# A change to a kernel

A Trainium2 kernel in raw Bass. Each change is traced through the code before it is run; then its result is given, and at the end why.

## The inputs

From the reference program:

~~~python
D_MODEL = 1024
BATCH = 1
SEQ = 1024
DEPTH = 1
GRID_W = 64
D_MIX = D_MODEL
D_ATTN = D_MIX // 2
D_FOUR = D_MIX - D_ATTN
N_HEADS_A = 8
HEAD_DIM = D_ATTN // N_HEADS_A
WIN_H = 8
WIN_W = 16
N_FOUR_GROUPS = 8
FOUR_GROUP_DIM = D_FOUR // N_FOUR_GROUPS
D_PROJ = 3 * D_ATTN + D_FOUR
N_EXPERT_GROUPS = 4
EXPERTS_PER_GROUP = 8
N_EXPERTS = N_EXPERT_GROUPS * EXPERTS_PER_GROUP
TOP_K_FINE = 2
D_EXPERT = D_MODEL // 4
RMS_EPS = 1e-6
kernel_name = "hymba_natten_fnet_hiermoe_encoder"
_drawn_inputs = setup_inputs
def setup_inputs(seed: int = 0) -> dict:
    key = jax.random.key(seed)
    ks = jax.random.split(key, 18)
    f32 = jnp.float32
    nrm = lambda k, shape, s: jax.random.normal(k, shape, f32) * s
    gain = lambda k, shape: 1.0 + 0.05 * jax.random.normal(k, shape, f32)
    return {
        "x": jax.random.normal(ks[0], (BATCH, SEQ, D_MODEL), f32),
        "norm_mix": gain(ks[1], (DEPTH, D_MODEL)),
        "w_in": nrm(ks[2], (DEPTH, D_MODEL, D_PROJ), D_MODEL ** -0.5),
        "rpb": nrm(ks[3], (DEPTH, N_HEADS_A, 2 * WIN_H - 1, 2 * WIN_W - 1), 0.5),
        "w_four": nrm(ks[4], (DEPTH, N_FOUR_GROUPS, FOUR_GROUP_DIM, FOUR_GROUP_DIM), FOUR_GROUP_DIM ** -0.5),
        "b_four": nrm(ks[5], (DEPTH, D_FOUR), 0.02),
        "g_attn_out": gain(ks[6], (DEPTH, D_ATTN)),
        "g_four_out": gain(ks[7], (DEPTH, D_FOUR)),
        "w_out": nrm(ks[8], (DEPTH, D_MIX, D_MODEL), D_MIX ** -0.5),
        "norm_moe": gain(ks[9], (DEPTH, D_MODEL)),
        "w_router_coarse": nrm(ks[10], (DEPTH, D_MODEL, N_EXPERT_GROUPS), D_MODEL ** -0.5),
        "b_router_coarse": nrm(ks[11], (DEPTH, N_EXPERT_GROUPS), 0.01),
        "w_router_fine": nrm(ks[12], (DEPTH, D_MODEL, N_EXPERTS), D_MODEL ** -0.5),
        "b_router_fine": nrm(ks[13], (DEPTH, N_EXPERTS), 0.01),
        "w_gate": nrm(ks[14], (DEPTH, N_EXPERTS, D_MODEL, D_EXPERT), D_MODEL ** -0.5),
        "w_up": nrm(ks[15], (DEPTH, N_EXPERTS, D_MODEL, D_EXPERT), D_MODEL ** -0.5),
        "w_down": nrm(ks[16], (DEPTH, N_EXPERTS, D_EXPERT, D_MODEL), D_EXPERT ** -0.5),
        "norm_final": gain(ks[17], (D_MODEL,)),
    }
def setup_inputs(seed=0):
    import zlib
    import numpy as np
    out = dict(_drawn_inputs(seed))
    spreads = {}
    factors = {'b_router_coarse': 13.188, 'b_router_fine': 4.128}
    for name, (base, spread) in spreads.items():
        noise = np.random.default_rng([zlib.crc32(name.encode()), seed]).standard_normal(out[name].shape)
        drawn = base * np.exp(spread * noise) if base else spread * noise
        out[name] = __import__('jax').numpy.asarray(drawn.astype(out[name].dtype))
    for name, factor in factors.items():
        out[name] = (out[name] * factor).astype(out[name].dtype)
    return out
~~~

## The kernel

This version passes the check below. Parts that the changes do not touch are left out, as marked.

~~~python
import concourse.bass as bass
import concourse.mybir as mybir
import numpy as np
from contextlib import ExitStack
P = 128
T, D = 1024, 1024
NT, KD = T // P, D // P
GRID_W, ROWS = 64, 16
HEADS, DH = 8, 64
WIN_H, WIN_W = 8, 16
DM = 512
NC = DM // P
QR, QC = 8, 16
KR, KC = 12, 32
NK = KR * KC
COL_BASE = (0, 8, 24, 32)
RPB_R, RPB_C = 2 * WIN_H - 1, 2 * WIN_W - 1
FG = 8
HALF = T // 2
NG, NF = 4, 32
EPG = NF // NG
FE = 256
CAP = P
BLOCKS = T // CAP
SLOTS = BLOCKS * NF * CAP
RING = 3
USES = [(NF - r + RING - 1) // RING for r in range(RING)]
SKIP = 1 << 20
EPS = 1e-6
BIG = 1e30
RPB_PAD = 160
RPB_N = HEADS * RPB_R * RPB_C
Z0 = (RPB_R // 2 - 4) * RPB_C - 1
G_LEN = (HEADS - 1) * RPB_R * RPB_C + (KR - 1 + RPB_R // 2) * RPB_C + (KC - 1) + RPB_C // 2 - Z0 + 1
C_ID, C_TRI, C_CC, C_SC = 0, 128, 256, 384
C_IOTA, C_IOTAM, C_GRP, C_SLOT, C_IOTA4, C_ALT = 512, 544, 576, 608, 640, 644
C_N = 648
S_SLOT, S_ROW, S_TILE = 0, P, P + 1
S_N = P + 1 + 2 * NT
# ... lines 40 to 77 left out
def build(nc, io, out):
    f32, f32r, bf16 = mybir.dt.float32, mybir.dt.float32r, mybir.dt.bfloat16
    i32, u32 = mybir.dt.int32, mybir.dt.uint32
    ALU, ACT, AX = mybir.AluOpType, mybir.ActivationFunctionType, mybir.AxisListType
    v_dram = nc.dram_tensor("v_rows", (T, DM), f32).ap()
    rpb_dram = nc.dram_tensor("rpb_padded", (1, RPB_N + 2 * RPB_PAD), f32)
    hn_dram = nc.dram_tensor("hn_rows", (T, D), f32).ap()
    slot_dram = nc.dram_tensor("slot_table", (SLOTS, 2), u32).ap()
    y_dram = nc.dram_tensor("y_rows", (2 * T, D), f32).ap()
# ... lines 87 to 96 left out
    BASE = 16512
    def at(name, kb, shape, dtype=f32):
        return nc.alloc_sbuf_tensor_at(name, shape, dtype, offset=BASE + int(kb * 32) * 32)
    def sem(name):
        return ctx.enter_context(nc.semaphore(name))
    with ctx:
        small = at("small", 0, [P, C_N])
        ident = small[:, C_ID:C_ID + P]
# ... lines 105 to 137 left out
        yT = at("yT", 52, [P, NC, T])
# ... lines 139 to 150 left out
        oT = at("oT", 148, [P, NC, T])
# ... lines 152 to 155 left out
        mT_hi = at("mT_hi", 68, [P, KD, T], f32r)
        mT_lo = at("mT_lo", 100, [P, KD, T], f32r)
        h = at("h", 36, [P, NT, D])
        x_res = at("x_res", 132, [P, 4, 512])
        hn = at("hn", 140, [P, 2, D])
        junk_h = at("junk_h", 148, [P, D])
        g_moe = at("g_moe", 152, [P, D])
        w_r = at("w_r", 156, [P, KD, NG + NF])
        b_r = at("b_r", 207.6, [P, NG + NF])
        fill = at("fill", 158, [P, 512], u32)
        hT = at("hT", 165, [P, 2, KD, P])
        lg = at("lg", 191, [P, NT, NG + NF])
        c_d = at("c_d", 192.2, [P, NT, NG])
        c_e = at("c_e", 192.4, [P, NT, NG])
        c_eq = at("c_eq", 192.6, [P, NT, NG])
        c_cand = at("c_cand", 192.8, [P, NT, NG])
        r8 = at("r8", 193, [P, 12, NT])
        f_m = at("f_m", 176, [P, NT, NF])
        f_eq = at("f_eq", 177, [P, NT, NF])
        f_cand = at("f_cand", 178, [P, NT, NF])
        oh1 = at("oh1", 197, [P, NT, NF])
# ... lines 177 to 215 left out
        bank = [ctx.enter_context(nc.psum_tensor(f"bank{i}", [P, 512], f32)) for i in range(8)]
# ... lines 217 to 220 left out
        HALVES, ONES, WBD_ZERO, ZEROS, ODD_ZERO, TRI = 1, 2, 3, 4, 5, 7
# ... lines 222 to 229 left out
        bm_set, s_done, s_shift, p_set, p_tr, pT_act, pT_dve, pv_done = (
            sem(n) for n in ("bm_set", "s_done", "s_shift", "p_set", "p_tr", "pT_act", "pT_dve", "pv_done"))
        o_inv, o_normed, o_sq, o_rs, o_scaled, o_tr, oT_set = (
            sem(n) for n in ("o_inv", "o_normed", "o_sq", "o_rs", "o_scaled", "o_tr", "oT_set"))
        wo_loaded = [sem(f"wo_loaded{i}") for i in range(3)]
        wo_gained, wo_hi_set, wo_lo_set, m_hi_set, m_lo_set, wo_done, h_part, h_set = (
            sem(n) for n in ("wo_gained", "wo_hi_set", "wo_lo_set", "m_hi_set", "m_lo_set", "wo_done", "h_part", "h_set"))
        xr_loaded = [sem(f"xr_loaded{i}") for i in range(4)]
        gmoe_in, router_in, filled = (sem(n) for n in ("gmoe_in", "router_in", "filled"))
        h_sq, h_rs, hn_set, h_tr, hT_set, r_done = (sem(n) for n in ("h_sq", "h_rs", "hn_set", "h_tr", "hT_set", "r_done"))
        hn_stored = [sem(f"hn_stored{i}") for i in range(2)]
        rt, c_sub, c_exp, d_sub, d_exp, oh_set, rank_done, slots_set, vals_set, slots_scattered = (
            sem(n) for n in ("rt", "c_sub", "c_exp", "d_sub", "d_exp", "oh_set", "rank_done", "slots_set", "vals_set", "slots_scattered"))
        slots_loaded, xg_zero, most_set, gu_half, amid_done, amid_set = (
            sem(n) for n in ("slots_loaded", "xg_zero", "most_set", "gu_half", "amid_done", "amid_set"))
        f_ssum, hT_set_act = (sem(n) for n in ("f_ssum", "hT_set_act"))
        slotc_in, sel_set, in_slot_set, table_done, table_set = (
            sem(n) for n in ("slotc_in", "sel_set", "in_slot_set", "table_done", "table_set"))
        gu_loaded = [sem(f"gu_loaded{i}") for i in range(RING)]
# ... lines 249 to 260 left out
        CHUNKS = [("u", 3 * DM), ("u", 3 * DM + 256), ("q", 0), ("q", 256), ("k", DM), ("k", DM + 256),
                  ("v", 2 * DM), ("v", 2 * DM + 256)]
        GROUPS = []
# ... lines 264 to 270 left out
        CHUNK_END = [sum(x[0] <= w for x in GROUPS) for w in range(len(CHUNKS))]
        BY_ACT = [g for g, (_, kind, _, half) in enumerate(GROUPS) if kind in "qk" or (kind == "u" and half == 1)]
        BY_DVE = [g for g in range(len(GROUPS)) if g not in BY_ACT]
        def u_group(c, half):
            return GROUPS.index((c // 2, "u", c % 2, half))
        def x_bank(t, j):
            return bank[4 + 2 * (t % 2) + j]
        def wait_evacuated(eng, g):
            if g in BY_ACT:
                eng.wait_ge(evac_act, BY_ACT.index(g) + 1)
            else:
                eng.wait_ge(evac_dve, BY_DVE.index(g) + 1)
        QT = [(a, b) for a in range(2) for b in range(4)]
        M = len(QT) * HEADS
        def wait_pT(eng, m):
            eng.wait_ge(pT_dve if m % 2 else pT_act, m // 2 + 1)
        def three(pe, dst, hi, lo, rhi, rlo, first, last):
            pe.matmul(dst, hi, rhi, start=first, stop=False)
            pe.matmul(dst, hi, rlo, start=False, stop=False)
            return pe.matmul(dst, lo, rhi, start=False, stop=last)
        def chunk_c(w):
            return CHUNKS[w][1]
        def slot(p, k, d):
            return (p + d) % 2, k + (p + d) // 2
        def ge(eng, which, value):
            if not isinstance(value, int) or value > 0:
                eng.wait_ge(which, value)
        def ring_at(l, b):
            return l % RING, USES[l % RING] * b + l // RING
        def expert_pass(eng, step, b):
            def peeled(l):
                step(l, l, NF * b + l, NF // 2 * b + l // 2, l % 2, lambda d: ring_at(l + d, b))
# ... lines 303 to 306 left out
                    def ring(d):
                        place, uses = ring_at(4 + u + d, b)
                        return place, uses + 2 * i
# ... lines 310 to 312 left out
        def all_blocks(eng, step, before=None):
            expert_pass(eng, step, 0)
            eng.wait_ge(most_set, 1)
            over = eng.value_load(most_i[0:1, 0:1])
            with eng.If(over > CAP):
                if before:
                    before()
                with eng.Fori(1, BLOCKS) as b:
                    expert_pass(eng, step, b)
            with eng.Else():
                eng.nop()
            eng.nop()
        @block.sync
        def _(sp):
            sp.dma_start(small[:], io["c_small"]).then_inc(consts_in, 16)
            sp.dma_start(slot_c[:], io["c_slots"]).then_inc(slotc_in, 16)
            for t in range(NT):
# ... lines 330 to 333 left out
                if t == 0:
                    for k, name in ((0, "norm_mix"), (8, "g_attn_out"), (12, "g_four_out"), (16, "b_four")):
                        src = io[name].rearrange("o (k p) -> (o k) p", p=P)
                        sp.dma_start(rows20[k:k + src.shape[0], :], src).then_inc(consts_in, 16)
            sp.wait_ge(init_set, WBD_ZERO)
            for g in range(FG):
# ... lines 340 to 362 left out
            for g in range(4):
                for j in range(4):
                    for lo_b, hi_b in ((0, 3), (1, 2)):
# ... lines 366 to 368 left out
                        dst = vk[32 * j:32 * j + 32, 4 * g + lo_b:4 * g + hi_b + 1:hi_b - lo_b, :]
                        sp.dma_start(dst, src).then_inc(vk_in, 16)
            sp.wait_ge(rpb_mid, 48)
            for i in range(QR):
                src = bass.AP(rpb_dram, RPB_PAD + Z0 - RPB_C * i - (QC - 1), [[1, QC], [1, G_LEN]])
                sp.dma_start(bias_g[QC * i:QC * i + QC, :], src).then_inc(bias_in, 16)
            sp.dma_start(mask[:].rearrange("p a b -> p (a b)"), io["c_mask"]).then_inc(bias_in, 16)
            sp.wait_ge(f_rs, 1)
            def load_wo(i):
                n, c = i // KD, i % KD
                if i >= 3:
                    sp.wait_ge(wo_lo_set, i - 2)
                sp.dma_start(wo_raw[:, i % 3, :], w_out[:, c, 512 * n:512 * n + 512]).then_inc(wo_loaded[i % 3], 16)
            def load_xr(i):
                n, t = i // NT, i % NT
                if i >= 4:
                    sp.wait_ge(h_part, i - 3)
                sp.dma_start(x_res[:, i % 4, :], x_rows[:, t, 512 * n:512 * n + 512]).then_inc(xr_loaded[i % 4], 16)
# ... lines 387 to 394 left out
            sp.dma_start(g_moe[:], io["norm_moe"].partition_broadcast(P).rearrange("p o n -> p (o n)")).then_inc(gmoe_in, 16)
            sp.dma_start(w_r[:, :, 0:NG], io["w_router_coarse"].rearrange("o (k p) n -> p (o k) n", p=P)).then_inc(router_in, 16)
            sp.dma_start(w_r[:, :, NG:], io["w_router_fine"].rearrange("o (k p) n -> p (o k) n", p=P)).then_inc(router_in, 16)
            sp.dma_start(b_r[:, 0:NG], io["b_router_coarse"].partition_broadcast(P).rearrange("p o n -> p (o n)")).then_inc(router_in, 16)
            sp.dma_start(b_r[:, NG:], io["b_router_fine"].partition_broadcast(P).rearrange("p o n -> p (o n)")).then_inc(router_in, 16)
            def store_hn(t):
                sp.wait_ge(hn_set, t + 1)
                sp.dma_start(hn_rows[:, t, :], hn[:, t % 2, :]).then_inc(hn_stored[t % 2], 16)
# ... lines 403 to 412 left out
            def one(ap, e):
                return ap[:, bass.ds(e, 1), :, :].rearrange("p o k n -> p (o k) n")
            def load_expert(e, r, split, gathers=0):
                if split is not None:
                    sp.wait_ge(gu_hi_set, 2 * split)
                    sp.wait_ge(gu_lo_set, 2 * split)
                sp.dma_start(gu_raw[r][:, :, 0, :], one(w_gate, e)).then_inc(gu_loaded[r], 16)
                sp.dma_start(gu_raw[r][:, :, 1, :], one(w_up, e)).then_inc(gu_loaded[r], 16)
                if split is not None:
                    sp.wait_ge(dn_hi_set, split)
                    sp.wait_ge(dn_lo_set, split)
                if gathers:
                    sp.wait_ge(idxx_set, gathers)
                sp.dma_start(dn_raw[r][:], one(w_down, e)).then_inc(dn_loaded[r], 16)
            def load_rest(b):
                with sp.Fori(1, NF // RING) as i:
                    for r in range(RING):
                        load_expert(RING * i + r, r, NF * b + RING * i + r - RING + 1)
                for l in range(NF // RING * RING, NF):
                    load_expert(l, l % RING, NF * b + l - RING + 1)
            load_expert(0, 0, None)
            load_expert(1, 1, None)
            sp.wait_ge(r_done, NT)
            sp.wait_ge(filled, 16)
            load_expert(2, 2, None, gathers=2)
# ... lines 438 to 468 left out
        def _(act):
            def split_w_hi(w):
                act.wait_ge(w_gained, w + 1)
                if w >= 2:
                    act.wait_ge(proj_done, CHUNK_END[w - 2])
                act.activation(w_hi[:, w % 2, :, :], w_raw[:, w % 2, :, :], ACT.Copy).then_inc(w_hi_set, 1)
            def x_square(t):
                act.wait_ge(x_loaded[t], 16)
                if t:
                    act.wait_ge(x_sq, t)
                act.activation(junk_x[:],
                               x_in[:, t, :], ACT.Square, accum_out=ss_x[:, t:t + 1]).then_inc(x_sq, 1)
# ... lines 481 to 483 left out
            for t in range(NT):
                if t + 2 < NT:
                    x_square(t + 2)
                for j in range(2):
                    act.wait_ge(x_tr, 2 * t + j + 1)
                    act.activation(xT_hi[:, 4 * j:4 * j + 4, t * P:(t + 1) * P], x_bank(t, j)[:, :].rearrange("p (k n) -> p k n", n=P),
                                   ACT.Copy).then_inc(x_hi, 1)
                if t == 3:
                    split_w_hi(0)
            split_w_hi(1)
            for g, (w, kind, s, half) in enumerate(GROUPS):
                if g in BY_ACT:
# ... lines 496 to 498 left out
                    if kind == "u":
                        if c >= 2:
                            wait_evacuated(act, u_group(c - 2, 0))
                        act.activation(u_top[:, c % 2, :], src, ACT.Copy).then_inc(evac_act, 1)
                    elif kind == "q":
                        dst = qT[:, c, 512 * half:512 * half + 512].rearrange("p (b i w) -> p i b w", b=4, i=QR)[:, :, :, ::-1]
                        act.activation(dst, src.rearrange("p (i b w) -> p i b w", i=QR, b=4), ACT.Copy, scale=-DH ** -0.5).then_inc(evac_act, 1)
                    else:
                        act.activation(kT[:, c, 512 * half:512 * half + 512], src, ACT.Copy).then_inc(evac_act, 1)
                last_of_chunk = g + 1 == len(GROUPS) or GROUPS[g + 1][0] != w
                if last_of_chunk and w + 2 < len(CHUNKS):
                    split_w_hi(w + 2)
                if g == 8:
                    act.wait_ge(m_done, 2)
                    for i in range(2):
                        act.activation(m_chan[:, i, :, :].rearrange("p c n -> p (c n)"), bank[6 + i][:, :], ACT.Copy).then_inc(m_set, 1)
            for i in range(4):
                act.wait_ge(f1_done, i + 1)
                act.activation(a_even[:, i, :], bank[4 + i][:, :], ACT.Copy).then_inc(f1_act, 1)
            act.wait_ge(amid_done, 1)
            act.activation(a_mid[:], bank[0][0:1, :], ACT.Copy).then_inc(amid_set, 1)
            def y_square(c):
                act.wait_ge(f2_dve, c + 1)
                act.activation(y_sq[:, c, :], yT[:, c, :], ACT.Square).then_inc(y_squared, 1)
            for c in range(NC):
                act.wait_ge(f2_done, 2 * c + 1)
# ... lines 525 to 531 left out
            def o_square(q):
                act.wait_ge(o_normed, q + 1)
                if q:
                    act.wait_ge(o_scaled, q)
                act.activation(junk_o[:], o_sb[:, q % 2, :], ACT.Square, accum_out=ss_o[:, q:q + 1]).then_inc(o_sq, 1)
            def o_scale(q):
                act.wait_ge(o_rs, q + 1)
                act.wait_ge(o_sq, q + 1)
                act.activation(o_sb[:, q % 2, :], o_sb[:, q % 2, :], ACT.Copy, scale=ss_o[:, q:q + 1]).then_inc(o_scaled, 1)
            def o_place(q):
                a, b = QT[q]
                act.wait_ge(o_tr, q + 1)
                dst = oT[:].rearrange("p c (r w) -> p c r w", w=GRID_W)[:, :, QR * a:QR * a + QR, QC * b:QC * b + QC]
                act.activation(dst, bank[7][:, :].rearrange("p (c r w) -> p c r w", c=NC, w=QC)[:, :, :, ::-1], ACT.Copy).then_inc(oT_set, 1)
            def split_wo_hi(i):
                n, c = i // KD, i % KD
                act.wait_ge(wo_gained, i + 1)
                act.activation(wo_hi[n][:, c, :], wo_raw[:, i % 3, :], ACT.Copy).then_inc(wo_hi_set, 1)
            def pT_copy(m):
                act.wait_ge(p_tr, m + 1)
                if m >= 2:
                    act.wait_ge(pv_done, m - 1)
                act.activation(pT[:, m % 2, :], bank[3 + m % 2][:, 0:NK], ACT.Copy).then_inc(pT_act, 1)
            for m in range(M):
                q, hd = m // HEADS, m % HEADS
# ... lines 557 to 567 left out
                if q:
                    if hd == 3:
                        o_square(q - 1)
                    if hd == 4:
                        o_scale(q - 1)
                    if hd == 7:
                        o_place(q - 1)
                if m >= 14 and m % 6 == 2 and (m - 14) // 6 < KD:
                    split_wo_hi((m - 14) // 6)
            o_square(7)
            o_scale(7)
            o_place(7)
            for t in range(NT):
                for j, src in ((0, oT), (1, yT)):
                    act.wait_ge(oT_set, 8)
                    act.activation(mT_hi[:, 4 * j:4 * j + 4, t * P:(t + 1) * P], src[:, :, t * P:(t + 1) * P], ACT.Copy).then_inc(m_hi_set, 1)
            for i in range(KD, 2 * KD):
                split_wo_hi(i)
            for t in range(NT + 1):
                if t < NT:
                    act.wait_ge(h_set, NT + t + 1)
                    act.activation(junk_h[:], h[:, t, :], ACT.Square, accum_out=ss_h[:, t:t + 1]).then_inc(h_sq, 1)
                if t >= 1:
                    u = t - 1
                    act.wait_ge(h_tr, 2 * u + 1)
                    if u >= 2:
                        act.wait_ge(r_done, u - 1)
                    act.activation(hT[:, u % 2, 0:4, :].rearrange("p k n -> p (k n)"), bank[4][:, :], ACT.Copy).then_inc(hT_set_act, 1)
            def gu_hi_half(r, j):
                act.activation(gu_hi[:, 4 * j:4 * j + 4, :], gu_raw[r][:, 4 * j:4 * j + 4, :, :].rearrange("p k a n -> p k (a n)"),
                               ACT.Copy).then_inc(gu_hi_set, 1)
            def dn_high(n1, p1, r, uses):
                act.wait_ge(dn_loaded[r], 16 * (uses + 1))
                ge(act, dn_done, n1 - 1)
                act.activation(dn_hi[:, p1, :, :], dn_raw[r][:], ACT.Copy).then_inc(dn_hi_set, 1)
            def first_splits(n1, r, uses):
                act.wait_ge(gu_loaded[r], 32 * (uses + 1))
                ge(act, gu_done, n1)
                gu_hi_half(r, 0)
                gu_hi_half(r, 1)
                dn_high(n1, 0, r, uses)
            def xgT_high(n1):
                act.wait_ge(xg_tr, n1 + 1)
                act.wait_ge(gu_done, n1) if not isinstance(n1, int) or n1 > 0 else None
                act.activation(xgT_hi[:, 0:4, :].rearrange("p k n -> p (k n)"), bank[2][:, :], ACT.Copy).then_inc(xgT_hi_set, 1)
                act.activation(xgT_hi[:, 4:8, :].rearrange("p k n -> p (k n)"), bank[3][:, :], ACT.Copy).then_inc(xgT_hi_set, 1)
            def step(l, e, n, k, p, ring):
                if l == 0:
# ... lines 616 to 625 left out
                if l != 0:
                    act.wait_ge(hid_tr, n)
                    act.activation(hidT_hi[:].rearrange("p k n -> p (k n)"), bank[4][:, 0:2 * P], ACT.Copy).then_inc(hidT_hi_set, 1)
                if l is None or l < NF - 1:
                    r, uses = ring(1)
# ... lines 631 to 648 left out
        def _(dve):
            def split_w_lo(w):
                dve.wait_ge(w_hi_set, w + 1)
                dve.tensor_tensor(w_lo[:, w % 2, :, :], w_raw[:, w % 2, :, :], w_hi[:, w % 2, :, :].bitcast(f32), ALU.subtract)\
                   .then_inc(w_lo_set, 1)
# ... lines 654 to 677 left out
            for g, (w, kind, s, half) in enumerate(GROUPS):
                if g in BY_DVE:
                    dve.wait_ge(proj_done, g + 1)
                    src = bank[g % 4][:, :]
                    if kind == "u":
# ... lines 683 to 688 left out
                        dve.tensor_tensor(u_even[:, c, 1:HALF], src[:, 1:HALF], rev, ALU.add)
                        dve.tensor_tensor(u_odd[:, c, 1:HALF], src[:, 1:HALF], rev, ALU.subtract).then_inc(evac_dve, 1)
                    else:
                        i = g - 24
                        if i >= 4:
                            dve.wait_ge(v_stored[i % 4], 16 * (i // 4))
                        dve.tensor_copy(v_out[:, i % 4, :], src[:, 0:256]).then_inc(evac_dve, 1)
                last_of_chunk = g + 1 == len(GROUPS) or GROUPS[g + 1][0] != w
                if last_of_chunk and w + 2 < len(CHUNKS):
# ... lines 698 to 701 left out
            dve.wait_ge(f_mid, 1)
            dve.tensor_tensor(yT[:, :, HALF:HALF + 1].rearrange("p c o -> p (c o)"), bank[4][:, 0:NC], b_four, ALU.add).then_inc(f_mid_set, 1)
            def sum_squares(c):
                dve.wait_ge(y_squared, c + 1)
                ge(dve, y_summed, c - 1)
                dve.tensor_tensor(y_sq[:, 0, :], y_sq[:, 0, :], y_sq[:, c, :], ALU.add).then_inc(y_summed, 1)
            for c in range(NC):
# ... lines 709 to 713 left out
                dve.tensor_tensor(yT[:, c, 0:HALF], y_tmp[:, c % 2, :], yo[:, :], ALU.subtract)
                dve.tensor_tensor(yT[:, c, T - 1:HALF:-1], y_tmp[:, c % 2, 1:HALF], yo[:, 1:HALF], ALU.add).then_inc(f2_dve, 1)
            def score(m):
                dve.wait_ge(s_done, m + 1)
                dve.wait_ge(bm_set, m + 1)
                if m >= 2:
                    dve.wait_ge(p_set, m - 1)
                dve.tensor_tensor_reduce(out=s_sb[:, m % 2, :], in0=bank[m % 3][:, 0:NK], in1=bm[:, m % 3, :], scale=1.0, scalar=3e38,
                                         op0=ALU.add, op1=ALU.min, accum_out=s_min[:, m % 4:m % 4 + 1]).then_inc(s_shift, 1)
            def pT_copy(m):
                dve.wait_ge(p_tr, m + 1)
                if m >= 2:
                    dve.wait_ge(pv_done, m - 1)
                dve.tensor_copy(pT[:, m % 2, :], bank[3 + m % 2][:, 0:NK]).then_inc(pT_dve, 1)
            def o_norm(q):
                dve.wait_ge(p_set, 8 * (q + 1))
                dve.reciprocal(r_inv[:, q % 2, :], r_sum[:, q % 2, :]).then_inc(o_inv, 1)
                dve.wait_ge(o_inv, q + 1)
                dve.wait_ge(pv_done, 8 * (q + 1))
                if q >= 2:
                    dve.wait_ge(o_tr, q - 1)
                dve.tensor_tensor(o_sb[:, q % 2, :].rearrange("p (h d) -> p h d", d=DH), bank[5 + q % 2][:, :].rearrange("p (h d) -> p h d", d=DH),
                                  r_inv[:, q % 2, :].unsqueeze(2).broadcast_to([P, HEADS, DH]), ALU.mult).then_inc(o_normed, 1)
            def split_wo_lo(i):
                n, c = i // KD, i % KD
                dve.wait_ge(wo_hi_set, i + 1)
                dve.tensor_tensor(wo_lo[n][:, c, :], wo_raw[:, i % 3, :], wo_hi[n][:, c, :].bitcast(f32), ALU.subtract).then_inc(wo_lo_set, 1)
# ... lines 741 to 745 left out
                if m == 2:
                    sum_squares(NC - 1)
                if m == 4:
                    dve.wait_ge(f_ssum, 1)
                    dve.tensor_copy(ss_f[:], bank[7][:, 0:NT]).then_inc(f_moved, 1)
                if m >= 8 and m % 8 == 2 and m // 8 - 1 < 7:
                    o_norm(m // 8 - 1)
                if m >= 16 and m % 6 == 4 and (m - 16) // 6 < KD:
                    split_wo_lo((m - 16) // 6)
            o_norm(7)
            def m_low(t):
                for j, src in ((0, oT), (1, yT)):
                    dve.wait_ge(m_hi_set, 2 * t + j + 1)
                    part = (slice(None), slice(4 * j, 4 * j + 4), slice(t * P, (t + 1) * P))
                    last = dve.tensor_tensor(mT_lo[part], src[:, :, t * P:(t + 1) * P], mT_hi[part].bitcast(f32), ALU.subtract)
                last.then_inc(m_lo_set, 1)
            def h_rows(i):
                n, t = i // NT, i % NT
                part = h[:, t, 512 * n:512 * n + 512]
                dve.wait_ge(wo_done, 2 * i + 2)
                dve.wait_ge(xr_loaded[i % 4], 16 * (i // 4 + 1))
                dve.scalar_tensor_tensor(part, bank[2 * (i % 2) + 1][:, :], ss_f[:, t:t + 1], x_res[:, i % 4, :], ALU.mult, ALU.add).then_inc(h_part, 1)
                dve.wait_ge(h_part, i + 1)
                dve.tensor_tensor(part, bank[2 * (i % 2)][:, :], part, ALU.add).then_inc(h_set, 1)
            for t in range(4):
                m_low(t)
            dve.wait_ge(f_rs, 1)
            h_rows(0)
            m_low(4)
            m_low(5)
            h_rows(1)
            m_low(6)
            m_low(7)
            for i in range(2, NT):
# ... lines 780 to 785 left out
            for t in range(NT + 1):
                if t < NT:
                    h_rows(NT + t)
                    dve.wait_ge(h_rs, t + 1)
                    if t >= 2:
                        dve.wait_ge(hn_stored[t % 2], 16 * (t // 2))
                        dve.wait_ge(h_tr, 2 * (t - 1))
                    dve.scalar_tensor_tensor(hn[:, t % 2, :], h[:, t, :], ss_h[:, t:t + 1], g_moe[:], ALU.mult, ALU.mult).then_inc(hn_set, 1)
                if t:
                    u = t - 1
                    dve.wait_ge(h_tr, 2 * u + 2)
                    if u >= 2:
                        dve.wait_ge(r_done, u - 1)
                    dve.tensor_copy(hT[:, u % 2, 4:8, :].rearrange("p k n -> p (k n)"), bank[5][:, :]).then_inc(hT_set, 1)
            dve.memset(xg[:].rearrange("p a n -> p (a n)"), 0.0).then_inc(xg_zero, 1)
            links = [0]
            def link(instruction):
                links[0] += 1
                instruction.then_inc(rt, 1)
                dve.wait_ge(rt, links[0])
            def over_tiles(ap, n):
                return ap.unsqueeze(1).broadcast_to([P, NT, n])
            def over_last(ap, n):
                return ap.unsqueeze(2).broadcast_to([P, NT, n])
            iota, iotam, grp = (small[:, c:c + NF] for c in (C_IOTA, C_IOTAM, C_GRP))
            c_max, gi, m1, e1, m2, dm, ex, gsum, den, den_r, tmp, e2 = (r8[:, i, :] for i in range(12))
            dve.wait_ge(r_done, NT)
            dve.wait_ge(router_in, 64)
            link(dve.tensor_tensor(lg[:], bank[6][:, 0:NT * (NG + NF)].rearrange("p (t n) -> p t n", n=NG + NF),
                                   over_tiles(b_r[:], NG + NF), ALU.add))
            link(dve.tensor_reduce(c_max, lg[:, :, 0:NG], AX.X, ALU.max))
            dve.tensor_tensor(c_d[:], lg[:, :, 0:NG], over_last(c_max, NG), ALU.subtract).then_inc(c_sub, 1)
            dve.wait_ge(c_sub, 1)
            link(dve.tensor_scalar(c_eq[:], c_d[:], 0.0, None, ALU.is_equal))
            link(dve.scalar_tensor_tensor(c_cand[:], c_eq[:], -100.0, over_tiles(small[:, C_IOTA4:C_IOTA4 + NG], NG), ALU.mult, ALU.add))
            link(dve.tensor_reduce(gi, c_cand[:], AX.X, ALU.min))
            link(dve.tensor_tensor(f_eq[:], over_tiles(grp, NF), over_last(gi, NF), ALU.is_equal))
            link(dve.tensor_scalar(f_eq[:], f_eq[:], -1.0, BIG, ALU.add, ALU.mult))
            link(dve.tensor_tensor(f_m[:], lg[:, :, NG:], f_eq[:], ALU.add))
            def best(value, index, one_hot):
                link(dve.tensor_reduce(value, f_m[:], AX.X, ALU.max))
                link(dve.tensor_tensor(f_eq[:], f_m[:], over_last(value, NF), ALU.is_equal))
                link(dve.scalar_tensor_tensor(f_cand[:], f_eq[:], -100.0, over_tiles(iota, NF), ALU.mult, ALU.add))
                link(dve.tensor_reduce(index, f_cand[:], AX.X, ALU.min))
                link(dve.tensor_tensor(one_hot, over_tiles(iotam, NF), over_last(index, NF), ALU.is_equal))
# ... lines 831 to 862 left out
            def place_all():
                link(dve.tensor_copy(rank_i[:], ranks))
                link(dve.tensor_single_scalar(rank_i[:], rank_i[:], 7, ALU.arith_shift_right))
                link(dve.tensor_copy(rank_b[:], rank_i[:]))
                link(dve.scalar_tensor_tensor(rank[:], rank_b[:], float(NF * CAP - CAP), ranks, ALU.mult, ALU.add))
                link(dve.tensor_tensor(rank[:], rank[:], over_tiles(small[:, C_SLOT:C_SLOT + NF], NF), ALU.add))
                dve.tensor_tensor(pick[:, 0, :, :], rank[:], oh1[:], ALU.mult)
                link(dve.tensor_tensor(pick[:, 1, :, :], rank[:], oh2[:], ALU.mult))
                link(dve.tensor_reduce(slot_f[:].rearrange("p c t -> p (c t)"), pick[:].rearrange("p c t n -> p (c t) n"), AX.X, ALU.add))
                dve.tensor_copy(slot_of[:], slot_f[:]).then_inc(slots_set, 1)
            def gu_lo_half(r, j, n1):
                dve.wait_ge(gu_hi_set, 2 * n1 + j + 1)
                dve.tensor_tensor(gu_lo[:, 4 * j:4 * j + 4, :], gu_raw[r][:, 4 * j:4 * j + 4, :, :].rearrange("p k a n -> p k (a n)"),
                                  gu_hi[:, 4 * j:4 * j + 4, :].bitcast(f32), ALU.subtract).then_inc(gu_lo_set, 1)
            def xgT_low(n1):
                for j in range(2):
                    dve.wait_ge(xgT_hi_set, 2 * n1 + j + 1)
                    dve.tensor_tensor(xgT_lo[:, 4 * j:4 * j + 4, :].rearrange("p k n -> p (k n)"), bank[2 + j][:, :],
                                      xgT_hi[:, 4 * j:4 * j + 4, :].rearrange("p k n -> p (k n)").bitcast(f32), ALU.subtract).then_inc(xgT_lo_set, 1)
            def y_rows_out(n2, p2, k2):
                dve.wait_ge(dn_done, n2 + 1)
                ge(dve, y_out[p2], 16 * k2)
                dve.tensor_copy(y_sb[:, p2, 0:512], bank[5][:, :])
                dve.tensor_copy(y_sb[:, p2, 512:], bank[6][:, :]).then_inc(y_set, 1)
# ... lines 887 to 931 left out
            def rms(ss, ready, value, done, n):
                pool.wait_ge(ready, value)
                pool.tensor_scalar(ss, ss, 1.0 / n, EPS, ALU.mult, ALU.add).then_inc(rms_mid, 1)
                rms_count[0] += 1
                pool.wait_ge(rms_mid, rms_count[0])
                e = half_neg[:, 0:1] if ss.shape[1] == 1 else half_neg[:, 0:1].broadcast_to(list(ss.shape))
                pool.tensor_tensor(ss, ss, e, ALU.pow).then_inc(done, 1)
            def gain_w(w):
                pool.wait_ge(w_loaded[w % 2], 16 * (w // 2 + 1))
                pool.tensor_tensor(w_raw[:, w % 2, :, :], w_raw[:, w % 2, :, :], g_mix.unsqueeze(2).broadcast_to([P, KD, 256]), ALU.mult)\
                    .then_inc(w_gained, 1)
            def gain_first(j):
                pool.wait_ge(w_loaded[0], 16)
                rows = slice(4 * j, 4 * j + 4)
                last = pool.tensor_tensor(w_raw[:, 0, rows, :], w_raw[:, 0, rows, :], g_mix[:, rows].unsqueeze(2).broadcast_to([P, 4, 256]), ALU.mult)
                if j == 1:
                    last.then_inc(w_gained, 1)
# ... lines 949 to 957 left out
            def gain_wo(i):
                n, c = i // KD, i % KD
                pool.wait_ge(wo_loaded[i % 3], 16 * (i // 3 + 1))
                pool.tensor_scalar(wo_raw[:, i % 3, :], wo_raw[:, i % 3, :], g_merged[:, c:c + 1], None, ALU.mult).then_inc(wo_gained, 1)
# ... lines 962 to 996 left out
            def scatter_slots():
                pool.wait_ge(filled, 16)
                pool.wait_ge(slots_set, 1)
                pool.wait_ge(vals_set, 3)
                for t in range(NT):
                    for c in range(2):
                        pool.indirect_dma_start(slot_dram, bass.IndirectOffsetOnAxis(ap=slot_of[:, c, t:t + 1], axis=0), slot_val[:, t, c, :], None)\
                            .then_inc(slots_scattered, 16)
            def gather(e2, n2, p2, k2):
                pool.tensor_tensor(idx_x[:, p2, :], slot_all[:, e2, 0:1], zero_i[:], ALU.add).then_inc(idxx_set, 1)
                pool.wait_ge(idxx_set, n2 + 1)
                pool.sem_inc(idx_seen, 1)
                pool.indirect_dma_start(xg[:, p2, :], None, hn_dram, bass.IndirectOffsetOnAxis(ap=idx_x[:, p2, :], axis=0),
                                        bounds_check=T - 1, oob_is_err=False).then_inc(xg_in[p2], 16)
            def scatter(e2, n2, p2, k2):
                pool.wait_ge(y_set, n2 + 1)
                ge(pool, y_out[p2], 16 * k2)
                pool.tensor_tensor(idx_y[:, p2, :], slot_all[:, e2, 1:2], zero_i[:], ALU.add).then_inc(idxy_set, 1)
                pool.wait_ge(idxy_set, n2 + 1)
                pool.sem_inc(idx_seen, 1)
                pool.indirect_dma_start(y_dram, bass.IndirectOffsetOnAxis(ap=idx_y[:, p2, :], axis=0), y_sb[:, p2, :], None,
                                        bounds_check=2 * T - 1, oob_is_err=False).then_inc(y_out[p2], 16)
            def dn_low(n1, p1, r):
                pool.wait_ge(dn_hi_set, n1 + 1)
                pool.tensor_tensor(dn_lo[:, p1, :, :], dn_raw[r][:], dn_hi[:, p1, :, :].bitcast(f32), ALU.subtract).then_inc(dn_lo_set, 1)
# ... lines 1022 to 1050 left out
        def _(pe):
            pe.wait_ge(consts_in, 80)
            pe.transpose(bank[7][:, 0:20], rows20[:], ident[0:20, 0:20]).then_inc(cols_tr, 1)
            def x_T(t):
                pe.wait_ge(x_scaled, t + 1)
                for j in range(2):
                    if t >= 2:
                        pe.wait_ge(x_lo, 2 * (t - 2) + j + 1)
                    for k in range(4):
                        d = 4 * j + k
                        last = pe.transpose(x_bank(t, j)[:, k * P:(k + 1) * P], x_in[:, t, d * P:(d + 1) * P], ident)
                    last.then_inc(x_tr, 1)
# ... lines 1063 to 1132 left out
            def scores(m):
                q, hd = m // HEADS, m % HEADS
                a, b = QT[q]
                rows = slice(DH * (hd % 2), DH * (hd % 2) + DH)
                if m >= 3:
                    pe.wait_ge(s_shift, m - 2)
                grid_k = kT[rows, hd // 2, :].rearrange("p (r w) -> p r w", w=GRID_W)
                pe.matmul(bank[m % 3][:, 0:NK].rearrange("p (r w) -> p r w", w=KC), qT[rows, hd // 2, q * P:(q + 1) * P],
                          grid_k[:, 4 * a:4 * a + KR, COL_BASE[b]:COL_BASE[b] + KC], start=True, stop=True).then_inc(s_done, 1)
            def probs_T(m):
                pe.wait_ge(p_set, m + 1)
                if m >= 2:
                    wait_pT(pe, m - 2)
                for j in range(3):
                    last = pe.transpose(bank[3 + m % 2][:, j * P:(j + 1) * P], p_sb[:, m % 2, j * P:(j + 1) * P], ident)
                last.then_inc(p_tr, 1)
            def values(m):
# ... lines 1150 to 1160 left out
                last.then_inc(pv_done, 1)
            def o_T(q):
                pe.wait_ge(o_scaled, q + 1)
                if q:
                    pe.wait_ge(oT_set, q)
                for c in range(NC):
                    last = pe.transpose(bank[7][:, c * P:(c + 1) * P], o_sb[:, q % 2, c * P:(c + 1) * P], ident)
                last.then_inc(o_tr, 1)
# ... lines 1169 to 1176 left out
                    values(m - 1)
                if m == 3:
                    pe.wait_ge(y_summed, NC - 1)
                    pe.wait_ge(init_set, ONES)
                    for t in range(NT):
                        last = pe.matmul(bank[7][:, t:t + 1], y_sq[:, 0, t * P:(t + 1) * P], ones_col[:], start=True, stop=True)
                    last.then_inc(f_ssum, 1)
                if m >= 8 and m % 8 == 7 and m < M:
                    o_T(m // 8 - 1)
            o_T(7)
            for i in range(2 * NT):
                n, t = i // NT, i % NT
                tok = slice(t * P, (t + 1) * P)
                if n == 0:
                    pe.wait_ge(m_lo_set, t + 1)
                if i >= 2:
                    pe.wait_ge(h_set, i - 1)
                for part in range(2):
                    for k in range(4):
                        c = 4 * part + k
                        if t == 0:
                            pe.wait_ge(wo_lo_set, KD * n + c + 1)
                        last = three(pe, bank[2 * (i % 2) + part][:, :], mT_hi[:, c, tok], mT_lo[:, c, tok],
                                     wo_hi[n][:, c, :], wo_lo[n][:, c, :], k == 0, k == 3)
                    last.then_inc(wo_done, 1)
                def hn_T(u):
                    pe.wait_ge(hn_set, u + 1)
                    for j in range(2):
                        if u and j == 0:
                            pe.wait_ge(hT_set_act, u)
                        if u and j == 1:
                            pe.wait_ge(hT_set, u)
                        for k in range(4):
                            d = 4 * j + k
                            last = pe.transpose(bank[4 + j][:, k * P:(k + 1) * P], hn[:, u % 2, d * P:(d + 1) * P], ident)
                        last.then_inc(h_tr, 1)
                def route(u):
                    pe.wait_ge(hT_set_act, u + 1)
                    pe.wait_ge(hT_set, u + 1)
                    pe.wait_ge(router_in, 64)
                    for k in range(KD):
                        last = pe.matmul(bank[6][:, u * (NG + NF):(u + 1) * (NG + NF)], hT[:, u % 2, k, :], w_r[:, k, :],
                                         start=(k == 0), stop=(k == KD - 1))
                    last.then_inc(r_done, 1)
                if n == 1 and t >= 1:
                    hn_T(t - 1)
                if n == 1 and t >= 2:
                    route(t - 2)
            route(NT - 2)
            hn_T(NT - 1)
            route(NT - 1)
            pe.wait_ge(oh_set, 1)
            pe.wait_ge(init_set, TRI)
            for t in range(NT + 1):
                dst = bank[7][:, t * NF:(t + 1) * NF]
                for u in range(min(t + 1, NT)):
                    last = pe.matmul(dst, tri_ones[:, 0 if u == t else 1, :], oh[:, u, :], start=(u == 0), stop=(u == min(t, NT - 1)))
            last.then_inc(rank_done, 1)
            pe.wait_ge(sel_set, 4)
            for c in range(2):
                pe.wait_ge(in_slot_set, c + 1)
# ... lines 1238 to 1241 left out
            def x_T(n1, p1, k1):
                pe.wait_ge(xg_in[p1], 16 * (k1 + 1))
                ge(pe, xgT_lo_set, 2 * n1)
                for d in range(KD):
                    last = pe.transpose(bank[2 + d // 4][:, d % 4 * P:(d % 4 + 1) * P], xg[:, p1, d * P:(d + 1) * P], ident)
                last.then_inc(xg_tr, 1)
            def gate_up(n, p, j):
                pe.wait_ge(gu_lo_set, 2 * n + j + 1)
                for k in range(4):
                    d = 4 * j + k
                    last = three(pe, bank[p][:, :], xgT_hi[:, d, :], xgT_lo[:, d, :], gu_hi[:, d, :], gu_lo[:, d, :], d == 0, d == KD - 1)
                last.then_inc(gu_done if j else gu_half, 1)
            def step(l, e, n, k, p, ring):
                if l == 0:
# ... lines 1256 to 1284 left out
_INPUTS = ("x", "norm_mix", "w_in", "rpb", "w_four", "b_four", "g_attn_out", "g_four_out", "w_out", "norm_moe",
           "w_router_coarse", "b_router_coarse", "w_router_fine", "b_router_fine", "w_gate", "w_up", "w_down", "norm_final")
def kernel(**inputs):
    import concourse.bacc as bacc
    from concourse.bass_utils import run_bass_kernel_spmd
    nc = bacc.Bacc("TRN2", target_bir_lowering=False, num_devices=1)
    arrays = {name: np.ascontiguousarray(inputs[name]) for name in _INPUTS}
    arrays.update(constants())
    io = {name: nc.dram_tensor(name, a.shape, mybir.dt.float32, kind="ExternalInput").ap() for name, a in arrays.items()}
    out = nc.dram_tensor("out", (1, T, D), mybir.dt.float32, kind="ExternalOutput").ap()
    build(nc, io, out)
    result = run_bass_kernel_spmd(nc, [arrays], core_ids=[0])
    return result.results[0]["out"]
~~~

## The check

Each version is built for the chip and then run in the instruction-level simulator with its race detector on. The run must end, and the outputs must be finite and agree with the reference within bounds. A version can fail by a data race, a semaphore race, a deadlock, NaN or inf, wrong values, a read of memory that it has not written, or a refusal by the build. The simulator fills memory that was never written with NaN and refuses most reads of bytes that still belong to an earlier tile.

## Change 1, to the kernel above

~~~diff
--- before.py
+++ after.py
@@ -164,6 +164,7 @@
         b_r = at("b_r", 207.6, [P, NG + NF])
         fill = at("fill", 158, [P, 512], u32)
         hT = at("hT", 165, [P, 2, KD, P])
+        lgT = at("lgT", 197, [NG + NF, NT, P])
         lg = at("lg", 191, [P, NT, NG + NF])
         c_d = at("c_d", 192.2, [P, NT, NG])
         c_e = at("c_e", 192.4, [P, NT, NG])
@@ -236,6 +237,7 @@
             sem(n) for n in ("wo_gained", "wo_hi_set", "wo_lo_set", "m_hi_set", "m_lo_set", "wo_done", "h_part", "h_set"))
         xr_loaded = [sem(f"xr_loaded{i}") for i in range(4)]
         gmoe_in, router_in, filled = (sem(n) for n in ("gmoe_in", "router_in", "filled"))
+        r_mul, lgT_set = sem("r_mul"), sem("lgT_set")
         h_sq, h_rs, hn_set, h_tr, hT_set, r_done = (sem(n) for n in ("h_sq", "h_rs", "hn_set", "h_tr", "hT_set", "r_done"))
         hn_stored = [sem(f"hn_stored{i}") for i in range(2)]
         rt, c_sub, c_exp, d_sub, d_exp, oh_set, rank_done, slots_set, vals_set, slots_scattered = (
@@ -574,15 +576,24 @@
                         o_place(q - 1)
                 if m >= 14 and m % 6 == 2 and (m - 14) // 6 < KD:
                     split_wo_hi((m - 14) // 6)
+            def split_m_hi(t):
+                act.wait_ge(s_done, M)
+                for j, src in ((0, oT), (1, yT)):
+                    act.wait_ge(oT_set, 4 if t < NT // 2 else 8)
+                    act.activation(mT_hi[:, 4 * j:4 * j + 4, t * P:(t + 1) * P], src[:, :, t * P:(t + 1) * P], ACT.Copy).then_inc(m_hi_set, 1)
+            split_m_hi(0)
             o_square(7)
+            split_m_hi(1)
             o_scale(7)
+            split_m_hi(2)
             o_place(7)
-            for t in range(NT):
-                for j, src in ((0, oT), (1, yT)):
-                    act.wait_ge(oT_set, 8)
-                    act.activation(mT_hi[:, 4 * j:4 * j + 4, t * P:(t + 1) * P], src[:, :, t * P:(t + 1) * P], ACT.Copy).then_inc(m_hi_set, 1)
+            for t in range(3, NT):
+                split_m_hi(t)
             for i in range(KD, 2 * KD):
                 split_wo_hi(i)
+            def lgT_copy(u):
+                act.wait_ge(r_mul, u + 1)
+                act.activation(lgT[:, u, :], bank[6][0:NG + NF, (u % 4) * P:(u % 4 + 1) * P], ACT.Copy).then_inc(lgT_set, 1)
             for t in range(NT + 1):
                 if t < NT:
                     act.wait_ge(h_set, NT + t + 1)
@@ -591,8 +602,12 @@
                     u = t - 1
                     act.wait_ge(h_tr, 2 * u + 1)
                     if u >= 2:
-                        act.wait_ge(r_done, u - 1)
+                        act.wait_ge(r_mul, u - 1)
                     act.activation(hT[:, u % 2, 0:4, :].rearrange("p k n -> p (k n)"), bank[4][:, :], ACT.Copy).then_inc(hT_set_act, 1)
+                if t >= 3:
+                    lgT_copy(t - 3)
+            lgT_copy(6)
+            lgT_copy(7)
             def gu_hi_half(r, j):
                 act.activation(gu_hi[:, 4 * j:4 * j + 4, :], gu_raw[r][:, 4 * j:4 * j + 4, :, :].rearrange("p k a n -> p k (a n)"),
                                ACT.Copy).then_inc(gu_hi_set, 1)
@@ -752,7 +767,6 @@
                     o_norm(m // 8 - 1)
                 if m >= 16 and m % 6 == 4 and (m - 16) // 6 < KD:
                     split_wo_lo((m - 16) // 6)
-            o_norm(7)
             def m_low(t):
                 for j, src in ((0, oT), (1, yT)):
                     dve.wait_ge(m_hi_set, 2 * t + j + 1)
@@ -767,7 +781,9 @@
                 dve.scalar_tensor_tensor(part, bank[2 * (i % 2) + 1][:, :], ss_f[:, t:t + 1], x_res[:, i % 4, :], ALU.mult, ALU.add).then_inc(h_part, 1)
                 dve.wait_ge(h_part, i + 1)
                 dve.tensor_tensor(part, bank[2 * (i % 2)][:, :], part, ALU.add).then_inc(h_set, 1)
-            for t in range(4):
+            m_low(0)
+            o_norm(7)
+            for t in range(1, 4):
                 m_low(t)
             dve.wait_ge(f_rs, 1)
             h_rows(0)
@@ -795,7 +811,7 @@
                     u = t - 1
                     dve.wait_ge(h_tr, 2 * u + 2)
                     if u >= 2:
-                        dve.wait_ge(r_done, u - 1)
+                        dve.wait_ge(r_mul, u - 1)
                     dve.tensor_copy(hT[:, u % 2, 4:8, :].rearrange("p k n -> p (k n)"), bank[5][:, :]).then_inc(hT_set, 1)
             dve.memset(xg[:].rearrange("p a n -> p (a n)"), 0.0).then_inc(xg_zero, 1)
             links = [0]
@@ -811,7 +827,7 @@
             c_max, gi, m1, e1, m2, dm, ex, gsum, den, den_r, tmp, e2 = (r8[:, i, :] for i in range(12))
             dve.wait_ge(r_done, NT)
             dve.wait_ge(router_in, 64)
-            link(dve.tensor_tensor(lg[:], bank[6][:, 0:NT * (NG + NF)].rearrange("p (t n) -> p t n", n=NG + NF),
+            link(dve.tensor_tensor(lg[:], bank[7][:, 0:NT * (NG + NF)].rearrange("p (t n) -> p t n", n=NG + NF),
                                    over_tiles(b_r[:], NG + NF), ALU.add))
             link(dve.tensor_reduce(c_max, lg[:, :, 0:NG], AX.X, ALU.max))
             dve.tensor_tensor(c_d[:], lg[:, :, 0:NG], over_last(c_max, NG), ALU.subtract).then_inc(c_sub, 1)
@@ -1183,7 +1199,6 @@
                     last.then_inc(f_ssum, 1)
                 if m >= 8 and m % 8 == 7 and m < M:
                     o_T(m // 8 - 1)
-            o_T(7)
             for i in range(2 * NT):
                 n, t = i // NT, i % NT
                 tok = slice(t * P, (t + 1) * P)
@@ -1199,6 +1214,8 @@
                         last = three(pe, bank[2 * (i % 2) + part][:, :], mT_hi[:, c, tok], mT_lo[:, c, tok],
                                      wo_hi[n][:, c, :], wo_lo[n][:, c, :], k == 0, k == 3)
                     last.then_inc(wo_done, 1)
+                if i == 0:
+                    o_T(7)
                 def hn_T(u):
                     pe.wait_ge(hn_set, u + 1)
                     for j in range(2):
@@ -1214,17 +1231,28 @@
                     pe.wait_ge(hT_set_act, u + 1)
                     pe.wait_ge(hT_set, u + 1)
                     pe.wait_ge(router_in, 64)
+                    if u >= 4:
+                        pe.wait_ge(lgT_set, u - 3)
                     for k in range(KD):
-                        last = pe.matmul(bank[6][:, u * (NG + NF):(u + 1) * (NG + NF)], hT[:, u % 2, k, :], w_r[:, k, :],
+                        last = pe.matmul(bank[6][0:NG + NF, (u % 4) * P:(u % 4 + 1) * P], w_r[:, k, :], hT[:, u % 2, k, :],
                                          start=(k == 0), stop=(k == KD - 1))
-                    last.then_inc(r_done, 1)
+                    last.then_inc(r_mul, 1)
+                def logits_T(u):
+                    pe.wait_ge(lgT_set, u + 1)
+                    pe.transpose(bank[7][:, u * (NG + NF):(u + 1) * (NG + NF)], lgT[:, u, :], ident[0:NG + NF, 0:NG + NF]).then_inc(r_done, 1)
                 if n == 1 and t >= 1:
                     hn_T(t - 1)
                 if n == 1 and t >= 2:
                     route(t - 2)
+                if n == 1 and t >= 4:
+                    logits_T(t - 4)
             route(NT - 2)
             hn_T(NT - 1)
+            logits_T(4)
+            logits_T(5)
             route(NT - 1)
+            logits_T(6)
+            logits_T(7)
             pe.wait_ge(oh_set, 1)
             pe.wait_ge(init_set, TRI)
             for t in range(NT + 1):
~~~

### Trace

1. The diff, hunk by hunk.
- Adds `lgT`, shape [36, 8, 128] fp32, at kb 197.
- Adds semaphores `r_mul`, `lgT_set`.
- ACT: the `mT_hi` copies become `split_m_hi(t)`, with `s_done >= M` and `oT_set >= 4` for t < 4. Tiles 0, 1 and 2 are interleaved with `o_square(7)`, `o_scale(7)`, `o_place(7)`. Adds `lgT_copy` (bank 6 to `lgT`).
- ACT: the `hT` reuse wait moves from `r_done` to `r_mul`; `lgT_copy(t - 3)` in the loop, 6 and 7 after it.
- DVE: `o_norm(7)` moves behind `m_low(0)`.
- DVE: the `hT` wait moves to `r_mul`; `lg` is read from bank 7.
- PE: `o_T(7)` moves behind projection tile i = 0.
- PE: `route` swaps operands and writes `bank[6][0:36, (u % 4) * P:...]`; `logits_T` transposes `lgT` into bank 7 and increments `r_done`.

2. Is `oT_set >= 4` enough for t < 4? Token tile t covers grid rows 2t and 2t+1, so t = 0..3 are rows 0..7. `o_place(q)` writes rows `QR * a` to `QR * a + 7`; q = 0..3 have a = 0. Four increments cover them. `o_place(7)` writes rows 8..15, disjoint from what `m_low(0..3)` reads. Tiles 4..7 wait for 8.

3. Do the earlier `mT` writes land on live buffers? `mT_hi` spans kb 68..100 and `mT_lo` kb 100..132. The new wait `s_done >= 64` covers the last reads of `qT` and `kT`. The places of the other attention buffers (`vk`, `pT`, `p_sb`, `o_sb`) are in lines left out. On ACT `split_m_hi(0)` waits on nothing for `values(63)`, so this point cannot be settled and the verdict does not rest on it.

4. Does the reordered tail of attention hang? ACT `split_m_hi(0)` needs `s_done` = 64 and `oT_set` >= 4, both reached in the loop; `m_hi_set` = 2. DVE `m_low(0)` gives `m_lo_set` = 1, then `o_norm(7)` needs `p_set` 64, `pv_done` 64, `o_tr` >= 6, all issued before the projection. ACT `o_square(7)` runs, `split_m_hi(1)`, `o_scale(7)` gives `o_scaled` = 8. PE i = 0 needs `m_lo_set` 1 and `wo_lo_set` up to 8, produced at m = 16..58. `o_T(7)` then gives `o_tr` = 8, ACT `o_place(7)` gives `oT_set` = 8, `split_m_hi(3)` follows, and DVE reaches `h_rows(0)`. No cycle here.

5. Banks 0 and 1 at projection i = 0, which no longer stands behind `o_T(7)`. The last DVE reads are `score(63)` (bank 0) and `score(61)` (bank 1). PE waited `p_set >= 64` in `probs_T(63)`, and its wait `m_lo_set >= 1` comes from a later DVE instruction. At i = 1, banks 2 and 3: bank 3 was last read by `pT_copy(62)`, which the left-out `values(62)` consumes, and i = 1 follows `o_T(7)` as all tiles did before. Both tiles have an ordering wait in front of them.

6. Does the router tail hang? PE at n = 1, t = 4 issues `hn_T(3)`, `route(2)`, `logits_T(0)`, the last needing `lgT_set >= 1`. ACT issues `lgT_copy(0)` in its trip t = 3, after the `hT` copy u = 2, needing `r_mul >= 1` from PE t = 2. `hn_T(3)` needs `hT_set_act >= 3`, that same trip. At PE t = 6, `route(4)` needs `lgT_set >= 1`. After the loop `route(6)` needs 3 (ACT trip 5); `logits_T(4)` needs 5 (ACT trip 7, `h_tr >= 13`, `r_mul >= 5`); `logits_T(5)` needs 6 (ACT trip 8, `h_tr >= 15` from `hn_T(7)`, issued just before). `route(7)`, then copies 6 and 7, and `r_done` ends at 8. Every count is reachable.

7. `hT` reuse. The copy for u overwrites `hT[:, u % 2]`, read by `route(u - 2)`, whose last matmul brings `r_mul` to u − 1. The moved waits match on both engines.

8. `lgT` in SBUF. A row is 8 × 128 × 4 = 4096 bytes, kb 197..201, over `oh1` at 197 and neighbours in left-out lines. `oh1` is written after `dve.wait_ge(r_done, NT)`, when all eight transposes have read `lgT`. Each `lgT[:, u, :]` is written by `lgT_copy(u)` before `logits_T(u)` passes `lgT_set >= u + 1`. Operands: stationary `w_r[:, k, :]` [128, 36], output 36 partitions × 128 columns; the transpose has the form of `rows20` with a 36-wide identity. These fit.

9. Bank 7. `logits_T` writes columns 0..287 after `m_lo_set >= 8`, which lies behind `o_place(7)` through `m_hi_set`. DVE reads them after `r_done >= 8`, and the rank matmuls wait `oh_set`. Ordered.

10. Bank 6, data. `route(u)` uses columns 128·(u % 4); reuse at u = 4 waits for `lgT_copy(0)`, at u = 7 for `lgT_copy(3)`. Each group opens with `start` and closes before the next, so clearing the written-bits harms no open sum. Byte for byte the accesses are ordered.

11. Bank 6, as a bank. Can ACT read it while PE writes it? Before the change the one read came after `r_done >= NT`. Now `lgT_copy(0)` reads columns 0..127, partitions 0..35, in ACT trip 3, right after the `hT` copy u = 2 that raises `hT_set_act` to 3. That increment is one of the waits of `route(2)`, which writes columns 256..383 of the same partitions; `route(2)` has no `lgT_set` wait, since `if u >= 4` is false. `lgT_copy(0)` waits only `r_mul >= 1`, and `route(2)` raises it to 3. Neither precedes the other by any semaphore, and both are released at about the same moment.

12. The pattern repeats: `lgT_copy(2)` in ACT trip 5 against `route(4)`, which waits only `lgT_set >= 1`; `lgT_copy(5)` against `route(7)`, which waits for 4, though here `logits_T(5)` before it has waited for 6 and closes that last pair. The Trainium skill, "PSUM — Partial Sum Buffer", states that a TensorE write and a ScalarE read on one bank and quadrant collide even at disjoint columns, and that the guard has to be by bank rather than by address. Partitions 0..35 put both accesses in quadrants 0 and 1.

13. Weighing. No hang and no wrong count turned up. The early `mT` writes of step 3 stay unsettled and would also show as a race. The unordered pair of steps 11 and 12, an ACT read of bank 6 beside PE's router matmuls for u = 2..6, stands on every schedule. The doubt is whether the detector treats disjoint columns of one bank as a conflict. The forecast is a data race of the PSUM bank-conflict kind on bank 6.

Verdict before the run: it fails with a data race (chance of passing: 35 in 100).

### Result

The version failed with a data race.

~~~text
PsumBankConflict: PSUM bank conflict (core 0): Activation READ(bank6) and the earlier PE WRITE(bank6) both use PSUM bank 6, partitions 0-31, and nothing orders them: the earlier instruction is PE instruction #1935 and engine Activation is only synchronized with PE instructions through #1923.
Prior Instruction I-7117 :  PE Matmult out=[dt.float32@bank6_set+128:[[512, 36], [1, 128]]] in=[dt.float32@hT_112_set+1920:[[2048, 128], [1, 128]], dt.float32@w_r_109_set+252:[[288, 128], [1, 36]]] start_tensor_calc=False stop_tensor_calc=True tile_size=(128, 64) tile_position=(0, 0)  update:S[r_mul]++1
Current Instruction I-1218 : ACT Activation wait:S[r_mul]>=1 out=[dt.float32@lgT_113_set:[[1024, 36], [1, 128]]] in=[dt.float32@bank6_set:[[512, 36], [1, 128]], 0, 1, 0] func=ActivationFunctionType.Copy  update:S[lgT_set]++1
~~~

## Trying a fix

Step 11 found this fault. The message's PE write at bank6+128 is the last matmul of `route(1)`, an even earlier partner than `route(2)`; ACT's `lgT_copy(0)` waits `r_mul` >= 1. Each `route(u)` must wait for `lgT_copy(u - 1)`; the tail must then issue `hn_T(7)` before `route(6)`.

~~~diff
--- before.py
+++ after.py
@@ -1232,6 +1232,6 @@
                     pe.wait_ge(hT_set, u + 1)
                     pe.wait_ge(router_in, 64)
-                    if u >= 4:
-                        pe.wait_ge(lgT_set, u - 3)
+                    if u:
+                        pe.wait_ge(lgT_set, u)
                     for k in range(KD):
                         last = pe.matmul(bank[6][0:NG + NF, (u % 4) * P:(u % 4 + 1) * P], w_r[:, k, :], hT[:, u % 2, k, :],
@@ -1247,6 +1247,6 @@
                 if n == 1 and t >= 4:
                     logits_T(t - 4)
+            hn_T(NT - 1)
             route(NT - 2)
-            hn_T(NT - 1)
             logits_T(4)
             logits_T(5)
~~~

With the wait, every router write follows the previous ACT read of bank 6, and `r_mul` orders the next read. In the loop `lgT_copy(u - 1)` needs only `hn_T(u + 1)` and `route(u - 1)`, both issued earlier. At u = 6 it needs `hn_T(7)`, hence the swap, whose own waits need no route later than `route(4)`. The main remaining risk is `lgT` at kb 197, which may overlie a live buffer from a left-out line. Chance of passing: 77 in 100.

The patched version passed the check.

The pass confirms the added order and a tail that ends; the patched version was not run on a chip. It cures the fault, giving up any overlap of an `lgT_copy` with the next `route`. "needs only" omits `h_set` >= NT + u + 3. "the tail must then" is too strong: moving ACT's copies before the `hT` copy would also do. The `lgT` risk rested on left-out lines. The swap was not tested alone.

## Why change 1 failed

The Trainium skill, "PSUM — Partial Sum Buffer", has the rule: two engines may not use one bank and quadrant at once, whatever the columns. Before the change, DVE read the router logits from bank 6 only after `dve.wait_ge(r_done, NT)`, when all router matmuls were finished. On a chip an overlap would raise a collision error and can corrupt the read (not run).

The trace in hindsight. Steps 11 and 12 decided it, with the right read and rule. Step 11 paired `lgT_copy(0)` with `route(2)`, also unordered; the reported write is `route(1)`, which the trace missed.

Step 13 is false in "router matmuls for u = 2..6": the range is u = 1..7. In the failing version `route(7)` stands behind `lgT_set >= 6` only, while `lgT_copy(6)` raises it to 7.

The result settles the doubt of step 13: disjoint columns conflict. Steps 3, 5 and 8 leaned on left-out lines (buffer places, `values`, neighbours of `oh1`). The patched version keeps the early `mT` writes of step 3 and the place of `lgT` of step 8, and the detector raised nothing at either.

To carry over. When a change rotates matmul outputs through column slices of one PSUM bank while ScalarE or VectorE drains earlier slices, check every read against every write to that bank and quadrant, starting with the first write after the one that the reader's wait counts. A wait that only guards reuse of the same columns does not keep the two engines apart.
